# A change to a kernel

A Trainium2 kernel in raw Bass. Each change is traced through the code before it is run; then its result is given, and at the end why.

## The inputs

From the reference program:

~~~python
D_MODEL = 1024
BATCH = 1
SEQ = 256
DEPTH = 2
MEM_LEN = 256
EPS = 1e-6
ROPE_THETA = 10000.0
A_HEADS = D_MODEL // 128
A_HEAD_DIM = 64
A_WIDTH = A_HEADS * A_HEAD_DIM
MOBA_BLOCK = 256
MOBA_TOPK = 3
MOBA_QCHUNK = 32
B_HEADS = D_MODEL // 128
B_NOPE = 64
B_ROPE = 32
B_VDIM = 64
B_Q_LORA = 3 * D_MODEL // 8
B_KV_LORA = D_MODEL // 4
B_WIDTH = B_HEADS * B_VDIM
ATTN_QBLOCK = 128
X_HEADS = 4
X_HEAD_DIM = 128
X_WIDTH = X_HEADS * X_HEAD_DIM
D_FF = ((8 * D_MODEL // 3 + 255) // 256) * 256
IN_WIDTH = 3 * A_WIDTH + B_Q_LORA + B_KV_LORA + B_ROPE + 2 * D_MODEL
kernel_name = "hybrid_moba_mla_gated_trunk"
F32 = jnp.float32
_drawn_inputs = setup_inputs
def setup_inputs(seed: int = 0) -> dict:
    key = jax.random.key(seed)
    ks = jax.random.split(key, 24)
    out_scale = (2 * DEPTH) ** -0.5
    def dense(k, shape, fan_in, scale=1.0):
        return jax.random.normal(k, shape, F32) * (scale * fan_in ** -0.5)
    def gain(k, shape):
        return 1.0 + 0.05 * jax.random.normal(k, shape, F32)
    L = DEPTH
    offsets = jax.random.randint(ks[2], (BATCH,), 0, 1024, dtype=jnp.int32)
    positions = offsets[:, None] + jnp.arange(SEQ, dtype=jnp.int32)[None, :]
    return {
        "x": jax.random.normal(ks[0], (BATCH, SEQ, D_MODEL), F32),
        "mem": jax.random.normal(ks[1], (BATCH, MEM_LEN, D_MODEL), F32),
        "positions": positions,
        "norm_mix": gain(ks[3], (L, D_MODEL)),
        "w_in": dense(ks[4], (L, D_MODEL, IN_WIDTH), D_MODEL),
        "q_lat_norm": gain(ks[5], (L, B_Q_LORA)),
        "w_uq": dense(ks[6], (L, B_Q_LORA, B_HEADS * (B_NOPE + B_ROPE)), B_Q_LORA),
        "kv_lat_norm": gain(ks[7], (L, B_KV_LORA)),
        "w_ukv": dense(ks[8], (L, B_KV_LORA, B_HEADS * (B_NOPE + B_VDIM)), B_KV_LORA),
        "w_branch_a": dense(ks[9], (L, A_WIDTH, D_MODEL), A_WIDTH),
        "w_branch_b": dense(ks[10], (L, B_WIDTH, D_MODEL), B_WIDTH),
        "w_out": dense(ks[11], (L, D_MODEL, D_MODEL), D_MODEL, out_scale),
        "norm_xattn": gain(ks[12], (L, D_MODEL)),
        "norm_mem": gain(ks[13], (L, D_MODEL)),
        "w_xq": dense(ks[14], (L, D_MODEL, X_WIDTH), D_MODEL),
        "w_xkv": dense(ks[15], (L, D_MODEL, 2 * X_WIDTH), D_MODEL),
        "w_xo": dense(ks[16], (L, X_WIDTH, D_MODEL), X_WIDTH, out_scale),
        "norm_ffn": gain(ks[17], (L, D_MODEL)),
        "w_gate_up": dense(ks[18], (L, D_MODEL, 2 * D_FF), D_MODEL),
        "w_down": dense(ks[19], (L, D_FF, D_MODEL), D_FF, out_scale),
        "norm_final": gain(ks[20], (D_MODEL,)),
    }
def setup_inputs(seed=0):
    import zlib
    import numpy as np
    out = dict(_drawn_inputs(seed))
    spreads = {}
    factors = {'norm_mix': 6.069,
     'q_lat_norm': 8.0,
     'kv_lat_norm': 8.0,
     'norm_xattn': 8.0,
     'norm_mem': 8.0}
    for name, (base, spread) in spreads.items():
        noise = np.random.default_rng([zlib.crc32(name.encode()), seed]).standard_normal(out[name].shape)
        drawn = base * np.exp(spread * noise) if base else spread * noise
        out[name] = __import__('jax').numpy.asarray(drawn.astype(out[name].dtype))
    for name, factor in factors.items():
        out[name] = (out[name] * factor).astype(out[name].dtype)
    return out
~~~

## The kernel

This version passes the check below. Parts that the changes do not touch are left out, as marked.

~~~python
from contextlib import ExitStack
import math
import numpy as np
import concourse.bass as bass
from concourse import mybir
F32 = mybir.dt.float32
F32R = mybir.dt.float32r
BF16 = mybir.dt.bfloat16
I32 = mybir.dt.int32
ALU = mybir.AluOpType
ACT = mybir.ActivationFunctionType
AX = mybir.AxisListType
P = 128
D = 1024
T = 256
TT = T // P
DEPTH = 2
DC = D // P
EPS = 1e-6
THETA = 10000.0
HA, DA = 8, 64
HB, NOPE, ROPE, VB = 8, 64, 32, 64
DB = NOPE + ROPE
QL, KL = 384, 256
LAT = QL + KL + ROPE
ZC = (QL + KL) // P
HX, DX = 4, 128
FF = 2816
FS = 256
NSLICE = FF // FS
HEADS = HA + HB
ALL_HEADS = HEADS + HX
SCALE_A = DA ** -0.5
SCALE_B = DB ** -0.5
SCALE_X = DX ** -0.5
MASKED = -1e30
Z_BANK = (6, 7, 0, 1, 2)
SPLIT = 2048
# ... lines 39 to 46 stand in the diff
G_MIX, G_X, G_MEM, G_FFN, G_LAT = 0, DC, 2 * DC, 3 * DC, 4 * DC
GAINS = G_LAT + ZC
# ... lines 49 to 58 left out
def tile_cut(n):
    if n in (T_LAT, T_LAT + 1):
        return 3, LAT
    if n == T_LAT + 2:
        return 2, LAT
    if T_UQ <= n < T_UKV:
        return 3, 384
    if n == T_UKV:
# ... lines 67 to 73 stand in the diff
    return s // 2 if s < HA else s - HA // 2
def last_head(u):
    return 2 * u + 1 if u < HA // 2 else u + HA // 2
class Steps:
    def __init__(self, eng, sem):
        self.eng, self.sem, self.base, self.n = eng, sem, 0, 0
    def start(self, base):
        self.base, self.n = base, 0
    def done(self, ins):
        self.n += 1
# ... lines 84 to 90 stand in the diff
        def sem(name):
            return ctx.enter_context(nc.semaphore(name))
        raw = [sb(f"raw{i}", [P, SPLIT]) for i in range(SLOTS)]
        w_hi = [sb(f"w_hi{i}", [P, SPLIT], F32R) for i in range(SLOTS)]
        w_lo = [sb(f"w_lo{i}", [P, SPLIT], F32R) for i in range(SLOTS)]
        x = sb("x", [P, DC, T])
        h_hi = sb("h_hi", [P, DC, T], F32R)
        h_lo = sb("h_lo", [P, DC, T], F32R)
        mem = sb("mem", [P, DC, T])
        m_hi = sb("m_hi", [P, DC, T], F32R)
# ... lines 101 to 106 stand in the diff
        q_b = sb("q_b", [P, TT, HB, DB])
        k_b = sb("k_b", [P, TT, HB, DB])
# ... lines 109 to 114 left out
        o_hi, o_lo = oz[:, 0, :, :], oz[:, 1, :, :]
        region = sb("region", [P, 16, T])
        flat = region[:, :, :].rearrange("p a b -> p (a b)")
        z = flat[:, 0:TT * LAT].rearrange("p (t n) -> p t n", t=TT)
        z_sq = flat[:, TT * LAT:TT * LAT + TT * (QL + KL)].rearrange("p (t n) -> p t n", t=TT)
        gate = region
# ... lines 121 to 127 stand in the diff
        prob = [sb(f"prob{i}", [P, 3 * P]) for i in range(2)]
        prob_t = [sb(f"prob_t{i}", [P, 3 * P]) for i in range(2)]
# ... lines 130 to 134 left out
        rstd_row = rstd_both[:, 0:T]
        rstd_col = rstd_both[:, T:T + TT]
        mem_rstd = sb("mem_rstd", [P, T + TT])
        mem_row, mem_col = mem_rstd[:, 0:T], mem_rstd[:, T:T + TT]
# ... lines 139 to 145 stand in the diff
        pos_f = sb("pos_f", [P, TT])
        angle, turns, trig = (q_b[:, :, :, :].rearrange("p t h n -> p (t h n)")[:, 192 * i:192 * i + 192]
# ... lines 148 to 152 left out
        ident = sb("ident", [P, P])
        ident_h = sb("ident_h", [P, P], BF16)
        mask = sb("mask", [P, P], BF16)
        mean_of = sb("mean_of", [P, P])
        ps = ctx.enter_context(nc.psum_tensor("ps", [P, 8, 512], F32))
        raw_landed = [sem(f"raw_landed{i}") for i in range(SLOTS)]
        w_hi_done = sem("w_hi_done")
        w_lo_done = sem("w_lo_done")
        tile_used = sem("tile_used")
        x_loaded = sem("x_loaded")
        mem_loaded = sem("mem_loaded")
        const_loaded = sem("const_loaded")
        consts_made = sem("consts_made")
# ... lines 166 to 171 stand in the diff
        gains_ready = sem("gains_ready")
        rope_mul = sem("rope_mul")
        rope_sum = sem("rope_sum")
# ... lines 175 to 198 left out
        o_lo_done = sem("o_lo_done")
# ... lines 200 to 209 left out
        g_scaled = sem("g_scaled")
        g_tanh = sem("g_tanh")
        hidden_gated = sem("hidden_gated")
# ... lines 213 to 227 stand in the diff
        @block.sync
        def _(sp):
# ... lines 230 to 236 left out
            def source(n):
# ... lines 238 to 261 left out
                if n < T_XO:
                    return xkv_v, 4 * (n - T_XV), half
                if n < T_FFN:
# ... lines 265 to 278 stand in the diff
                    sp.wait_ge(w_lo_done, l * TILES + n + 1)
                    load(l, n + SLOTS)
                with sp.Fori(0, LOOPS) as k:
                    for j in range(3):
                        sp.wait_ge(w_lo_done, l * TILES + k * 3 + (T_LOOP - SLOTS + j + 1))
                        slot = (T_LOOP + j) % SLOTS
                        if j == 1:
                            src = down_v[l, :, bass.ds(k * 2 + 2, 2), :]
                            dst = with_slots[slot].rearrange("p (c n) -> p c n", c=2)
                        else:
# ... lines 289 to 304 stand in the diff
        @block.gpsimd
        def _(pool):
            step = Steps(pool, pool_step)
# ... lines 308 to 316 left out
            def add_squares(src, ready, done):
                for p in range(4):
                    ready(p)
                    pair = src[:, 2 * p:2 * p + 2, :].rearrange("p c t -> p (c t)")
                    step.done(nc.gpsimd.tensor_tensor(temp[:, p, :], pair, pair, ALU.mult))
                    if p:
                        last = nc.gpsimd.tensor_tensor(temp[:, 0, :], temp[:, 0, :], temp[:, p, :], ALU.add)
# ... lines 324 to 331 stand in the diff
                add_squares(x, lambda p: pool.wait_ge(x_ready, l * 12 + p + 1), sums_ready)
                for i in range(4):
                    pool.wait_ge(rope_mul, l * 4 + i + 1)
                    out = (q_a, k_a)[i // 2][:, i % 2, :]
# ... lines 336 to 341 stand in the diff
                for t in range(TT):
                    last = nc.gpsimd.tensor_tensor(k_b[:, t, :, NOPE:DB],
                                                   ka[:, t, :].unsqueeze(1).broadcast_to([P, HB, ROPE]),
                                                   kb[:, t, :].unsqueeze(1).broadcast_to([P, HB, ROPE]), ALU.add)
                last.then_inc(kpe_sum, 1)
                for i in range(4):
                    pool.wait_ge(qb_mul, l * 4 + i + 1)
                    half, t = divmod(i, 2)
                    a = temp[:, 1 + i // 2, 256 * (i % 2):256 * (i % 2) + 128].rearrange("p (h n) -> p h n", h=4)
                    b = temp[:, 1 + i // 2, 256 * (i % 2) + 128:256 * (i % 2) + 256]\
# ... lines 352 to 369 stand in the diff
                    act.wait_ge(tile_used, l * TILES + (n - SLOTS + 2))
                elif n == 2:
                    act.wait_ge(tile_used, l * TILES + 1)
# ... lines 373 to 382 stand in the diff
                for c in chunks:
                    if c % 2 == 0:
                        act.wait_ge(x_ready, l * 12 + 4 * norm + c // 2 + 1)
                    nc.scalar.activation(h_hi[:, c, :], x[:, c, :], ACT.Copy,
                                         scale=gain[:, g0 + c:g0 + c + 1]).then_inc(h_hi_done, 1)
# ... lines 388 to 407 left out
            def merge_split(l, p):
                act.wait_ge(merge_ready, l * 4 + p + 1)
                nc.scalar.activation(h_hi[:, 2 * p:2 * p + 2, :], gate[:, 2 * p:2 * p + 2, :],
                                     ACT.Copy).then_inc(merge_hi, 1)
# ... lines 412 to 427 stand in the diff
                                             scale=rstd_col[:, t:t + 1]).then_inc(lat_copied, 1)
                split(l, T_V + 2)
# ... lines 430 to 533 left out
                with act.Fori(0, LOOPS) as k:
                    def loop_split(j):
# ... lines 536 to 538 left out
                        act.wait_ge(tile_used, l * TILES + k * 3 + (n - SLOTS + 2))
                        nc.scalar.activation(w_hi[slot][:, :], raw[slot][:, :], ACT.Copy).then_inc(w_hi_done, 1)
                    hidden_split(l * NSLICE + k + 1)
                    loop_split(0)
# ... lines 543 to 550 stand in the diff
            V = nc.vector
            def split(l, n):
                dve.wait_ge(w_hi_done, l * TILES + n + 1)
                c, m = tile_cut(n % TILES)
                V.tensor_tensor(w_lo[n % SLOTS][:, 0:c * m], raw[n % SLOTS][:, 0:c * m],
                                w_hi[n % SLOTS][:, 0:c * m].bitcast(F32), ALU.subtract).then_inc(w_lo_done, 1)
# ... lines 557 to 571 left out
            dve.wait_ge(act_step, 2)
            for c_t, s_t, f0, m in ((cos_a, sin_a, 0, 32), (cos_b, sin_b, 32, 16)):
                V.tensor_copy(c_t[:, :, 0:m], trig[:, 1, :, f0:f0 + m])
                V.tensor_copy(c_t[:, :, m:2 * m], trig[:, 1, :, f0:f0 + m])
# ... lines 576 to 581 stand in the diff
                n = src.shape[-1]
                v, t = work[:, 0:n], work[:, n:2 * n]
                step.done(V.tensor_scalar(v, src, EPS, None, ALU.add))
                step.done(V.tensor_scalar(y.bitcast(I32), v.bitcast(I32), -0.5, float(0x5F3759DF), ALU.mult, ALU.add))
                for i in range(3):
                    step.done(V.tensor_tensor(t, y, y, ALU.mult))
                    step.done(V.scalar_tensor_tensor(out=t, in0=t, scalar=-0.5, in1=v, op0=ALU.mult, op1=ALU.mult))
                    last = V.scalar_tensor_tensor(out=y, in0=t, scalar=1.5, in1=y, op0=ALU.add, op1=ALU.mult)
                    if i < 2:
# ... lines 591 to 601 stand in the diff
                for c in chunks:
                    dve.wait_ge(h_hi_done, l * 24 + 8 * norm + c + 1)
                    V.scalar_tensor_tensor(out=h_lo[:, c, :], in0=x[:, c, :], scalar=gain[:, g0 + c:g0 + c + 1],
                                           in1=h_hi[:, c, :].bitcast(F32), op0=ALU.mult,
                                           op1=ALU.subtract).then_inc(h_lo_done, 1)
# ... lines 607 to 652 left out
            def add_to_x(pair, b, factor):
                V.scalar_tensor_tensor(out=x[:, 2 * pair:2 * pair + 2, :], in0=banks(b), scalar=factor,
                                       in1=x[:, 2 * pair:2 * pair + 2, :], op0=ALU.mult,
                                       op1=ALU.add).then_inc(x_ready, 1)
# ... lines 657 to 667 left out
            def hidden_scale(b):
                V.tensor_tensor(ff_g, banks(b), wide(rstd_row[:, :], 2), ALU.mult).then_inc(g_scaled, 1)
            def hidden_gate(i):
                dve.wait_ge(g_tanh, i + 1)
# ... lines 672 to 693 stand in the diff
                step.done(last)
                used(l, T_Q + 1)
# ... lines 696 to 701 left out
                rope_a(l, 3)
# ... lines 703 to 708 stand in the diff
                rstd(lat_rstd[:, :, :].rearrange("p t n -> p (t n)"), lat_ms[:, :, :].rearrange("p t n -> p (t n)"),
                     work).then_inc(lat_rstd_ready, 1)
# ... lines 711 to 749 left out
                for s in range(HEADS):
# ... lines 751 to 754 left out
                    if s % 2 == 0:
# ... lines 756 to 762 stand in the diff
                        head_norm(l, s)
                        dve.wait_ge(m_hi_done, l * 8 + g + 1)
                        V.scalar_tensor_tensor(out=m_lo[:, g, :], in0=mem[:, g, :],
                                               scalar=gain[:, G_MEM + g:G_MEM + g + 1],
                                               in1=m_hi[:, g, :].bitcast(F32), op0=ALU.mult,
# ... lines 768 to 773 stand in the diff
                    used(l, T_XK + j)
                    V.tensor_tensor(xk[:, 2 * j:2 * j + 2, :], banks(2 + j), wide(mem_row[:, :], 2),
                                    ALU.mult).then_inc(xk_copied, 1)
# ... lines 777 to 800 left out
                for j, b in enumerate(((4, 5), (6, 7), (0, 1), (2, 3))):
                    used(l, T_OUT + j)
                    add_to_x(j, b, 0.5)
                    if j < 3:
# ... lines 805 to 814 stand in the diff
                    step.done(V.reciprocal(row_inv[j][:, :], row_sum[j][:, :]))
                    for t in range(TT):
                        last = V.tensor_scalar(xp[j][:, t, :], xp[j][:, t, :], row_inv[j][:, t:t + 1], None, ALU.mult)
                    last.then_inc(prob_ready, 1)
# ... lines 819 to 835 left out
                for r in range(2):
                    dve.wait_ge(o_hi_done, l * 10 + 8 + r + 1)
                    V.tensor_tensor(o_lo[:, 2 * r:2 * r + 2, :], banks(4 + r),
                                    o_hi[:, 2 * r:2 * r + 2, :].bitcast(F32), ALU.subtract).then_inc(o_lo_done, 1)
                split(l, T_XO + 2)
                used(l, T_XO)
                add_to_x(0, 6, 1.0)
# ... lines 843 to 862 stand in the diff
                hidden_scale(4)
# ... lines 864 to 867 left out
                with dve.Fori(0, LOOPS) as k:
# ... lines 869 to 877 left out
                    dve.wait_ge(tile_used, l * TILES + k * 3 + (T_LOOP + 2))
                    hidden_scale(4)
# ... lines 880 to 900 stand in the diff
            def cut(n):
                c, m = tile_cut(n)
                hi = w_hi[n % SLOTS][:, 0:c * m].rearrange("p (c n) -> p c n", c=c)
                lo = w_lo[n % SLOTS][:, 0:c * m].rearrange("p (c n) -> p c n", c=c)
                return hi, lo
# ... lines 906 to 919 left out
            def three(out, hi, lo, c, col, ah, al, begin, end, open_bank=False):
                wh, wl = hi[:, c, col:col + P], lo[:, c, col:col + P]
# ... lines 922 to 935 stand in the diff
                for c in range(DC):
# ... lines 937 to 940 left out
            def halves(b):
                return [ps[:, b, 0:T], ps[:, b, T:2 * T]]
            def split_done(l, n):
# ... lines 944 to 958 stand in the diff
                    pe.wait_ge(qb_copied, l * 4 + 4)
# ... lines 960 to 992 left out
            def attend(l, s):
                pe.wait_ge(prob_copied, l * ALL_HEADS + s + 1)
                r = s // 2
                if r >= 2 and s % 2 == 0:
                    pe.wait_ge(o_lo_done, l * 10 + r - 1)
                part = slice(64 * (s % 2), 64 * (s % 2) + 64)
                v = [v_a[:, t, DA * s:DA * s + DA] if s < HA else v_b[:, t, s - HA, :] for t in range(TT)]
                mm(ps[part, r % 2, 0:T], v[0], prob_t[s % 2][:, 0:T], start=True, stop=False)
# ... lines 1001 to 1007 stand in the diff
                    split_done(l, T_Q + i)
                    hi, lo = cut(T_Q + i)
                    for c in range(4):
                        h_ready(l, 0, 4 * i + c)
                        for t in range(TT):
                            ah = h_hi[:, 4 * i + c, t * P:t * P + P]
                            al = h_lo[:, 4 * i + c, t * P:t * P + P]
                            mm(ps[:, 4 + t, :], ah, hi[:, c, :], start=(i + c == 0), stop=False)
# ... lines 1016 to 1033 stand in the diff
                             i == 1).then_inc(tile_used, 1)
                    if i == 0:
                        pe.wait_ge(lat_copied, l * 4 + 4)
                        pe.wait_ge(rope_mul, l * 4 + 4)
# ... lines 1038 to 1089 left out
                for j, bank in enumerate((4, 6, 0, 2)):
                    split_done(l, T_OUT + j)
                    as_chunks_come(T_OUT + j, h_hi, h_lo, [ps[:, bank, 0:T], ps[:, bank + 1, 0:T]],
                                   lambda c: pe.wait_ge(merge_lo, l * 4 + max(2, c // 2 + 1))
                                   if j == 0 and c % 2 == 0 else None).then_inc(tile_used, 1)
                for j, bank in enumerate((4, 6)):
                    split_done(l, T_XQ + j)
# ... lines 1097 to 1104 stand in the diff
                        ins = mm(ps[:, j, t * T:t * T + T], xq[:, j, t * P:t * P + P], xk[:, j, :], start=True,
                                 stop=True)
                    ins.then_inc(scored, 1)
# ... lines 1108 to 1118 left out
                def x_attend(j):
# ... lines 1120 to 1125 left out
                    ins.then_inc(attended, 1)
                x_turn(0)
                for j in range(HX):
# ... lines 1129 to 1155 stand in the diff
                pe.wait_ge(a_lo_done, l * NSLICE + 1)
                down((T_FFN + 3) % SLOTS, first=True).then_inc(tile_used, 1)
                split_done(l, T_FFN + 4)
                by_feature(T_FFN + 4, h_hi, h_lo, halves(5)).then_inc(tile_used, 1)
                with pe.Fori(0, LOOPS) as k:
                    pe.wait_ge(w_lo_done, l * TILES + k * 3 + (T_LOOP + 1))
                    pe.wait_ge(g_scaled, l * NSLICE + k + 2)
                    by_feature(T_LOOP, h_hi, h_lo, halves(4)).then_inc(tile_used, 1)
                    pe.wait_ge(w_lo_done, l * TILES + k * 3 + (T_LOOP + 2))
                    pe.wait_ge(a_lo_done, l * NSLICE + k + 2)
# ... lines 1166 to 1175 stand in the diff
    def columns(g, chunks):
        g = np.asarray(g)
        g = g.reshape(g.shape[:-1] + (chunks, P))
        return np.moveaxis(g, -1, 0)
# ... lines 1180 to 1186 stand in the diff
        "xT": np.asarray(inputs["x"])[0].T, "memT": np.asarray(inputs["mem"])[0].T,
        "positions": np.asarray(inputs["positions"]).reshape(TT, P).T, "freqs": np.tile(freq, (P, 1)), "gains": gains,
# ... lines 1189 to 1191 left out
        arrays[n] = np.asarray(inputs[n])
    arrays = {n: np.ascontiguousarray(a) for n, a in arrays.items()}
# ... lines 1194 to 1200 stand in the diff
~~~

## The check

Each version is built for the chip and then run in the instruction-level simulator with its race detector on. The run must end, and the outputs must be finite and agree with the reference within bounds. A version can fail by a data race, a semaphore race, a deadlock, NaN or inf, wrong values, a read of memory that it has not written, or a refusal by the build. The simulator fills memory that was never written with NaN and refuses most reads of bytes that still belong to an earlier tile. The race detector takes semaphore waits and drains, with what follows from them, as order. Queue order serves between TensorE's matmuls and transposes, except in the row-tile case below; on another engine it does not order a compute instruction's write after an earlier compute instruction's read, whatever the distance. It also counts as data races, when nothing orders them, two engines on one PSUM bank and 32-partition quadrant, reads included; two matmuls from different row tiles of one tiling mode into one bank and quadrant; and two Pool instructions in which different Q7 cores both read or both write the same 16 partitions, the cores being counted from each operand's start partition. A wait on an engine's compute instruction covers its earlier compute instructions. Most reads of SBUF or PSUM bytes last written under another tensor's name are refused, padding included.

## Change 1, to the kernel above

~~~diff
--- before.py
+++ after.py
@@ -39,8 +39,9 @@
 T_Q, T_K, T_LAT, T_V, T_UQ, T_UKV, T_GATE = 0, 2, 4, 7, 9, 11, 12
 T_XK, T_BRANCH, T_OUT, T_XQ, T_XV, T_XO, T_FFN = 20, 22, 26, 30, 32, 34, 36
 T_LOOP = T_FFN + 5
-LOOPS = NSLICE - 2
-T_LAST = T_LOOP + 3 * LOOPS
+LOOPS = NSLICE - 3
+T_END = T_LOOP + 3 * LOOPS
+T_LAST = T_END + 3
 TILES = T_LAST + 1
 SLOTS = 3
 assert TILES % SLOTS == 0 and T_LOOP % SLOTS == 2
@@ -67,7 +68,7 @@
         return 2, 1024
     if n < T_UQ or T_BRANCH <= n < T_OUT or T_XV <= n < T_FFN:
         return 4, 512
-    if n == T_FFN + 3 or n == T_LAST:
+    if n in (T_FFN + 3, T_LAST - 1, T_LAST):
         return 2, D
     return 8, 256
 def turn_of(s):
@@ -84,7 +85,7 @@
         ins.then_inc(self.sem, 1)
         self.eng.wait_ge(self.sem, self.base + self.n)
 def trunk(nc, xT, memT, positions, freqs, gains, w_in, w_uq, w_ukv, w_branch_a, w_branch_b, w_out,
-          w_xq, w_xkv, w_xo, w_gate_up, w_down, outT):
+          w_xq, w_xkv, w_xo, w_gate_up, w_down, out):
     with ExitStack() as ctx:
         def sb(name, shape, dt=F32):
             return ctx.enter_context(nc.sbuf_tensor(name, shape, dt))
@@ -101,6 +102,8 @@
         m_lo = sb("m_lo", [P, DC, T], F32R)
         a_hi = m_hi[:, 0:2, :]
         a_lo = m_lo[:, 0:2, :]
+        a_hi_last = m_hi[:, 2:4, :]
+        a_lo_last = m_lo[:, 2:4, :]
         q_a = sb("q_a", [P, TT, HA * DA])
         k_a = sb("k_a", [P, TT, HA * DA])
         v_a = sb("v_a", [P, TT, HA * DA])
@@ -121,7 +124,8 @@
         xp = [region[:, 2 * j:2 * j + 2, :] for j in range(HX)]
         xpt = [region[:, 8 + 2 * j:10 + 2 * j, :] for j in range(2)]
         ff_g, ff_t, ff_m = (region[:, 2 * j:2 * j + 2, :] for j in range(3))
-        y = region[:, 0:8, :]
+        x_gain = region[:, 0:8, :]
+        y = flat[:, 8 * T:16 * T].rearrange("p (t n) -> p t n", t=TT)
         temp = sb("temp", [P, 4, 512])
         square_sum = sb("square_sum", [P, T])
         qk_t = [sb(f"qk_t{i}", [P, 4 * P]) for i in range(2)]
@@ -139,7 +143,7 @@
         x_scale = sb("x_scale", [P, TT])
         lat_ms = sb("lat_ms", [P, TT, 2])
         lat_rstd = sb("lat_rstd", [P, TT, 2])
-        gain_all = sb("gain_all", [P, DEPTH * GAINS + DC])
+        gain_all = sb("gain_all", [P, (DEPTH + 1) * GAINS])
         gain = sb("gain", [P, GAINS])
         freq = sb("freq", [P, 48])
         pos_i = sb("pos_i", [P, TT], I32)
@@ -166,6 +170,7 @@
         x_ready = sem("x_ready")
         h_hi_done = sem("h_hi_done")
         h_lo_done = sem("h_lo_done")
+        pair_done = sem("pair_done")
         sums_ready = sem("sums_ready")
         stat_done = sem("stat_done")
         rstd_ready = sem("rstd_ready")
@@ -213,15 +218,17 @@
         hidden_ready = sem("hidden_ready")
         a_hi_done = sem("a_hi_done")
         a_lo_done = sem("a_lo_done")
-        final_sums = sem("final_sums")
+        final_squared = sem("final_squared")
+        final_scaled = sem("final_scaled")
+        final_turned = sem("final_turned")
         final_stat = sem("final_stat")
-        y_ready = sem("y_ready")
+        y_ready = [sem("y_ready_act"), sem("y_ready_dve")]
         stored = sem("stored")
         pool_step = sem("pool_step")
         dve_step = sem("dve_step")
         act_step = sem("act_step")
-        DVE_STEPS = 2 + 2 * ALL_HEADS + 4 + 1 + NSLICE + 4 * 10
-        POOL_STEPS = 3 * 7
+        DVE_STEPS = 2 + 2 * ALL_HEADS + 4 + 1 + NSLICE + 5 * 10
+        POOL_STEPS = 4 * 7
         def wide(row, n):
             return row.unsqueeze(1).broadcast_to([P, n, T])
         block = ctx.enter_context(nc.Block())
@@ -265,14 +272,17 @@
                     return xo_v, 0, 512 * (n - T_XO)
                 return {T_FFN: (gu_v, 0, 0), T_FFN + 1: (gu_v, 0, FF), T_FFN + 2: (gu_v, 0, FS),
                         T_FFN + 3: (down_v, 0, 0), T_FFN + 4: (gu_v, 0, FF + FS),
-                        T_LAST: (down_v, 2 * (NSLICE - 1), 0)}[n]
+                        T_END: (gu_v, 0, FS * (NSLICE - 1)), T_END + 1: (gu_v, 0, FF + FS * (NSLICE - 1)),
+                        T_END + 2: (down_v, 2 * (NSLICE - 2), 0), T_LAST: (down_v, 2 * (NSLICE - 1), 0)}[n]
             def load(l, n):
                 w, c0, col = source(n)
                 c, m = tile_cut(n)
                 dst = raw[n % SLOTS][:, 0:c * m].rearrange("p (c n) -> p c n", c=c)
                 sp.dma_start(dst, w[l, :, c0:c0 + c, col:col + m]).then_inc(raw_landed[n % SLOTS], 16)
-            for n in range(SLOTS):
-                load(0, n)
+            load(0, 0)
+            sp.dma_start(x[:, :, :], xT.rearrange("(c p) t -> p c t", p=P)).then_inc(x_loaded, 16)
+            load(0, 1)
+            load(0, 2)
             with_slots = [raw[i][:, :] for i in range(SLOTS)]
             with sp.Fori(0, DEPTH) as l:
                 for n in range(T_LOOP - SLOTS):
@@ -289,16 +299,18 @@
                             src = gu_v[l, :, :, bass.ds(k * FS + (2 * FS + (FF if j else 0)), FS)]
                             dst = with_slots[slot].rearrange("p (c n) -> p c n", c=8)
                         sp.dma_start(dst, src).then_inc(raw_landed[slot], 16)
-                sp.wait_ge(w_lo_done, l * TILES + T_LAST - SLOTS + 1)
-                load(l, T_LAST)
+                for n in range(T_END, TILES):
+                    sp.wait_ge(w_lo_done, l * TILES + n - SLOTS + 1)
+                    load(l, n)
                 following = (l + 1) % DEPTH
                 for n in range(SLOTS):
                     sp.wait_ge(w_lo_done, l * TILES + T_LAST - 1 + n)
                     load(following, n)
             for j in range(4):
-                sp.wait_ge(y_ready, 2 * j + 2)
-                sp.dma_start(outT.rearrange("(c p) t -> p c t", p=P)[:, 2 * j:2 * j + 2, :],
-                             y[:, 2 * j:2 * j + 2, :]).then_inc(stored, 16)
+                t, half = divmod(j, 2)
+                sp.wait_ge(y_ready[half], t + 1)
+                sp.dma_start(out[t * P:t * P + P, 512 * half:512 * half + 512],
+                             y[:, t, 512 * half:512 * half + 512]).then_inc(stored, 16)
             for i in range(SLOTS):
                 sp.wait_ge(raw_landed[i], 16 * (DEPTH * (TILES // SLOTS) + 1))
             sp.wait_ge(stored, 64)
@@ -324,8 +336,8 @@
                         step.done(last)
                 nc.gpsimd.tensor_tensor(square_sum[:, :], temp[:, 0, 0:T], temp[:, 0, T:2 * T],
                                         ALU.add).then_inc(done, 1)
-            add_squares(mem, lambda p: pool.wait_ge(mem_loaded, 16), sums_ready)
-            pool.wait_ge(stat_done, 1)
+            pool.wait_ge(x_loaded, 16)
+            pool.sem_inc(x_ready, 4)
             start = step.n
             with pool.Fori(0, DEPTH) as l:
                 step.start(l * POOL_STEPS + start)
@@ -336,6 +348,9 @@
                     a = temp[:, 2 * (i % 2), :]
                     b = temp[:, 2 * (i % 2) + 1, :]
                     nc.gpsimd.tensor_tensor(out, a, b, ALU.add).then_inc(rope_sum, 1)
+                pool.wait_ge(stat_done, l * 4 + 1)
+                pool.wait_ge(rope_sum, l * 4 + 4)
+                add_squares(mem, lambda p: pool.wait_ge(mem_loaded, 16), sums_ready)
                 pool.wait_ge(kpe_mul, l + 1)
                 ka = temp[:, 0, 0:64].rearrange("p (t n) -> p t n", t=TT)
                 kb = temp[:, 0, 64:128].rearrange("p (t n) -> p t n", t=TT)
@@ -352,18 +367,21 @@
                         .rearrange("p (h n) -> p h n", h=4)
                     nc.gpsimd.tensor_tensor(q_b[:, t, 4 * half:4 * half + 4, NOPE:DB], a, b,
                                             ALU.add).then_inc(qb_sum, 1)
+                for n in range(T_GATE + 2, T_XK + 2):
+                    pool.wait_ge(w_hi_done, l * TILES + n + 1)
+                    pool.wait_ge(w_lo_done, l * TILES + n)
+                    c, m = tile_cut(n)
+                    nc.gpsimd.tensor_tensor(w_lo[n % SLOTS][:, 0:c * m], raw[n % SLOTS][:, 0:c * m],
+                                            w_hi[n % SLOTS][:, 0:c * m].bitcast(F32),
+                                            ALU.subtract).then_inc(w_lo_done, 1)
                 add_squares(x, lambda p: pool.wait_ge(x_ready, l * 12 + 4 + p + 1), sums_ready)
                 add_squares(x, lambda p: pool.wait_ge(x_ready, l * 12 + 8 + p + 1), sums_ready)
             assert step.n == POOL_STEPS, step.n
-            step.start(DEPTH * POOL_STEPS + start)
-            add_squares(x, lambda p: pool.wait_ge(x_ready, DEPTH * 12 + p + 1), final_sums)
         @block.scalar
         def _(act):
-            act.dma_start(x[:, :, :], xT.rearrange("(c p) t -> p c t", p=P)).then_inc(x_loaded, 16)
             act.dma_start(gain_all[:, :], gains).then_inc(const_loaded, 16)
             act.dma_start(freq[:, :], freqs).then_inc(const_loaded, 16)
             act.dma_start(pos_i[:, :], positions).then_inc(const_loaded, 16)
-            act.dma_start(mem[:, :, :], memT.rearrange("(c p) t -> p c t", p=P)).then_inc(mem_loaded, 16)
             def split(l, n):
                 act.wait_ge(raw_landed[n % SLOTS], (l * (TILES // SLOTS) + n // SLOTS + 1) * 16)
                 if n >= SLOTS:
@@ -373,10 +391,11 @@
                 c, m = tile_cut(n % TILES)
                 nc.scalar.activation(w_hi[n % SLOTS][:, 0:c * m], raw[n % SLOTS][:, 0:c * m],
                                      ACT.Copy).then_inc(w_hi_done, 1)
+            act.wait_ge(act_step, 1)
+            nc.scalar.activation(trig[:, :, :, :], angle[:, :, :, :], ACT.Sin).then_inc(act_step, 1)
             split(0, 0)
             split(0, 1)
-            act.wait_ge(act_step, 1)
-            nc.scalar.activation(trig[:, :, :, :], angle[:, :, :, :], ACT.Sin).then_inc(act_step, 1)
+            act.dma_start(mem[:, :, :], memT.rearrange("(c p) t -> p c t", p=P)).then_inc(mem_loaded, 16)
             def used(l, n):
                 act.wait_ge(tile_used, l * TILES + n + 2)
             def h_split(l, norm, chunks, g0):
@@ -412,16 +431,16 @@
             def hidden_tanh(i):
                 act.wait_ge(g_scaled, i + 1)
                 nc.scalar.activation(ff_t, ff_g, ACT.Tanh, scale=0.5).then_inc(g_tanh, 1)
-            def hidden_split(i):
+            def hidden_split(i, dst=a_hi):
                 act.wait_ge(hidden_ready, i + 1)
-                nc.scalar.activation(a_hi, ff_m, ACT.Copy).then_inc(a_hi_done, 1)
+                nc.scalar.activation(dst, ff_m, ACT.Copy).then_inc(a_hi_done, 1)
             with act.Fori(0, DEPTH) as l:
                 act.wait_ge(gains_ready, l + 1)
                 h_split(l, 0, range(DC), G_MIX)
                 for n in range(T_LAT + 3):
                     split(l, n + 2)
                 used(l, T_LAT + 2)
-                act.wait_ge(rstd_ready, l * 3 + 2)
+                act.wait_ge(rstd_ready, l * 4 + 1)
                 for t in range(TT):
                     for i in range(2):
                         nc.scalar.activation(z[:, t, 336 * i:336 * i + 336], ps[:, 2 * t + i, 0:336], ACT.Copy,
@@ -543,8 +562,22 @@
                     hidden_tanh(l * NSLICE + k + 2)
                     loop_split(1)
                     loop_split(2)
-                hidden_split(l * NSLICE + (NSLICE - 1))
+                hidden_split(l * NSLICE + (NSLICE - 2))
+                split(l, T_END + 2)
+                hidden_tanh(l * NSLICE + (NSLICE - 1))
+                split(l, T_END + 3)
+                hidden_split(l * NSLICE + (NSLICE - 1), a_hi_last)
+                split(l, TILES)
                 split(l, TILES + 1)
+            for p in range(4):
+                act.wait_ge(x_ready, DEPTH * 12 + p + 1)
+                nc.scalar.activation(temp[:, p, :].rearrange("p (c t) -> p c t", c=2), x[:, 2 * p:2 * p + 2, :],
+                                     ACT.Square).then_inc(final_squared, 1)
+            act.wait_ge(final_stat, 2)
+            for t in range(TT):
+                act.wait_ge(final_turned, t + 1)
+                nc.scalar.activation(y[:, t, 0:512], ps[:, 4 + 2 * t, :], ACT.Copy,
+                                     scale=rstd_col[:, t:t + 1]).then_inc(y_ready[0], 1)
         @block.vector
         def _(dve):
             step = Steps(dve, dve_step)
@@ -576,6 +609,7 @@
                 V.tensor_scalar(s_t[:, :, 0:m], trig[:, 0, :, f0:f0 + m], -1.0, None, ALU.mult)
                 last = V.tensor_copy(s_t[:, :, m:2 * m], trig[:, 0, :, f0:f0 + m])
             step.done(last)
+            V.tensor_copy(gain[:, :], gain_all[:, 0:GAINS]).then_inc(gains_ready, 1)
             split(0, 0)
             split(0, 1)
             def rstd(y, src, work):
@@ -591,11 +625,6 @@
                         step.done(last)
                 return last
             work = temp[:, 2:4, :].rearrange("p a b -> p (a b)")
-            dve.wait_ge(stat_done, 1)
-            rstd(mem_rstd[:, :], ps[:, 0, 0:T + TT], q_b[:, :, :, :].rearrange("p t h n -> p (t h n)")[:, 768:1536])\
-                .then_inc(rstd_ready, 1)
-            dve.wait_ge(x_loaded, 16)
-            dve.sem_inc(x_ready, 4)
             def used(l, n):
                 dve.wait_ge(tile_used, l * TILES + n + 2)
             def h_split(l, norm, chunks, g0):
@@ -672,22 +701,21 @@
                 step.done(V.scalar_tensor_tensor(out=ff_m, in0=ff_t, scalar=1.0, in1=ff_g, op0=ALU.add,
                                                  op1=ALU.mult))
                 V.tensor_tensor(ff_m, ff_m, wide(rstd_row[:, :], 2), ALU.mult).then_inc(hidden_gated, 1)
-            def hidden_times_up(i):
+            def hidden_times_up(i, hi=a_hi, lo=a_lo):
                 dve.wait_ge(hidden_gated, i + 1)
                 V.tensor_tensor(ff_m, ff_m, banks(5), ALU.mult).then_inc(hidden_ready, 1)
                 dve.wait_ge(a_hi_done, i + 1)
-                V.tensor_tensor(a_lo, ff_m, a_hi.bitcast(F32), ALU.subtract).then_inc(a_lo_done, 1)
+                V.tensor_tensor(lo, ff_m, hi.bitcast(F32), ALU.subtract).then_inc(a_lo_done, 1)
             start = step.n
             with dve.Fori(0, DEPTH) as l:
                 step.start(l * DVE_STEPS + start)
-                V.tensor_copy(gain[:, :], gain_all[:, bass.ds(l * GAINS, GAINS)]).then_inc(gains_ready, 1)
                 dve.wait_ge(gains_ready, l + 1)
                 h_split(l, 0, range(DC), G_MIX)
                 split(l, 2)
                 split(l, 3)
-                dve.wait_ge(stat_done, l * 3 + 2)
+                dve.wait_ge(stat_done, l * 4 + 1)
                 rstd(rstd_both[:, :], ps[:, 0, 0:T + TT], work).then_inc(rstd_ready, 1)
-                dve.wait_ge(rstd_ready, l * 3 + 2)
+                dve.wait_ge(rstd_ready, l * 4 + 1)
                 for t in range(TT):
                     V.tensor_scalar(cos_ar[:, t, :], cos_a[:, t, :], rstd_col[:, t:t + 1], None, ALU.mult)
                     last = V.tensor_scalar(sin_ar[:, t, :], sin_a[:, t, :], rstd_col[:, t:t + 1], None, ALU.mult)
@@ -703,6 +731,9 @@
                 split(l, 6)
                 split(l, 7)
                 split(l, 8)
+                dve.wait_ge(stat_done, l * 4 + 2)
+                rstd(mem_rstd[:, :], ps[:, 4, 0:T + TT], work).then_inc(rstd_ready, 1)
+                dve.wait_ge(rstd_ready, l * 4 + 2)
                 split(l, 9)
                 dve.wait_ge(lat_squared, l * 4 + 4)
                 dve.wait_ge(rope_sum, l * 4 + 4)
@@ -756,7 +787,6 @@
                         if g >= 1:
                             gate_scale(l, g - 1)
                         head_norm(l, s)
-                        split(l, T_GATE + 2 + g)
                         if g >= 1:
                             o_pair(l, g - 1)
                     else:
@@ -768,6 +798,7 @@
                                                op1=ALU.subtract).then_inc(m_lo_done, 1)
                 prob_copy(l, HEADS - 1)
                 gate_scale(l, 7)
+                dve.wait_ge(w_lo_done, l * TILES + T_XK + 2)
                 split(l, T_XK + 2)
                 o_pair(l, HEADS // 2 - 1)
                 for j in range(2):
@@ -805,10 +836,10 @@
                         split(l, T_OUT + 3 + j)
                 h_split(l, 1, range(DC), G_X)
                 split(l, T_XQ + 2)
-                dve.wait_ge(stat_done, l * 3 + 3)
+                dve.wait_ge(stat_done, l * 4 + 3)
                 step.done(rstd(rstd_col, ps[:, 0, T:T + TT], work))
                 V.tensor_scalar(x_scale[:, :], rstd_col[:, :], SCALE_X, None, ALU.mult).then_inc(rstd_ready, 1)
-                dve.wait_ge(rstd_ready, l * 3 + 3)
+                dve.wait_ge(rstd_ready, l * 4 + 3)
                 split(l, T_XQ + 3)
                 def x_norm(j):
                     dve.wait_ge(exp_done, l * ALL_HEADS + HEADS + j + 1)
@@ -843,20 +874,23 @@
                 add_to_x(1, 7, 1.0)
                 split(l, T_XO + 3)
                 h_split(l, 2, range(4), G_FFN)
+                dve.wait_ge(pair_done, l * 4 + 1)
+                add_to_x(2, 0, 1.0)
+                h_split(l, 2, range(4, 6), G_FFN)
                 used(l, T_XO + 1)
-                add_to_x(2, 0, 1.0)
                 add_to_x(3, 1, 1.0)
-                h_split(l, 2, range(4, DC), G_FFN)
+                h_split(l, 2, range(6, DC), G_FFN)
+                dve.wait_ge(h_lo_done, l * 24 + 24)
+                V.tensor_copy(gain[:, :], gain_all[:, bass.ds(l * GAINS + GAINS, GAINS)]).then_inc(gains_ready, 1)
                 split(l, T_FFN + 2)
-                dve.wait_ge(stat_done, l * 3 + 4)
+                dve.wait_ge(stat_done, l * 4 + 4)
                 rstd(rstd_row, ps[:, 4, 0:T], work).then_inc(rstd_ready, 1)
-                dve.wait_ge(rstd_ready, l * 3 + 4)
+                dve.wait_ge(rstd_ready, l * 4 + 4)
                 used(l, T_FFN)
                 hidden_scale((6, 7))
                 hidden_gate(l * NSLICE)
                 split(l, T_FFN + 3)
                 used(l, T_FFN + 1)
-                dve.wait_ge(rstd_ready, l * 3 + 4)
                 hidden_times_up(l * NSLICE)
                 split(l, T_FFN + 4)
                 used(l, T_FFN + 2)
@@ -880,21 +914,36 @@
                     loop_split(1)
                     hidden_gate(l * NSLICE + k + 2)
                     loop_split(2)
-                assert step.n == 1 and done + LOOPS == DVE_STEPS, (step.n, done + LOOPS, DVE_STEPS)
-                used(l, T_LAST - 1)
-                hidden_times_up(l * NSLICE + (NSLICE - 1))
+                assert step.n == 1 and done + LOOPS + 1 == DVE_STEPS, (step.n, done + LOOPS + 1, DVE_STEPS)
+                step.start(l * DVE_STEPS + (start + done + LOOPS))
+                used(l, T_END - 1)
+                hidden_times_up(l * NSLICE + (NSLICE - 2))
+                split(l, T_END + 2)
+                used(l, T_END)
+                hidden_scale(4)
+                split(l, T_END + 3)
+                hidden_gate(l * NSLICE + (NSLICE - 1))
+                used(l, T_END + 1)
+                hidden_times_up(l * NSLICE + (NSLICE - 1), a_hi_last, a_lo_last)
+                split(l, TILES)
                 split(l, TILES + 1)
+                for p in range(3):
+                    dve.wait_ge(pair_done, l * 4 + 2 + p)
+                    add_to_x(p, p, 0.5)
                 used(l, T_LAST)
-                for p in range(4):
-                    add_to_x(p, p, 0.5)
+                add_to_x(3, 3, 0.5)
+            dve.wait_ge(gains_ready, DEPTH + 1)
+            dve.wait_ge(x_ready, (DEPTH + 1) * 12 - 8)
+            for c in range(DC):
+                V.tensor_scalar(x_gain[:, c, :], x[:, c, :], gain[:, c:c + 1], None, ALU.mult).then_inc(final_scaled, 1)
+            step.start(DEPTH * DVE_STEPS + start)
             dve.wait_ge(final_stat, 1)
-            step.start(DEPTH * DVE_STEPS + start)
-            rstd(rstd_row, ps[:, 4, 0:T], work).then_inc(final_stat, 1)
+            rstd(rstd_col, ps[:, 0, 0:TT], work).then_inc(final_stat, 1)
             dve.wait_ge(final_stat, 2)
-            for c in range(DC):
-                V.scalar_tensor_tensor(out=y[:, c, :], in0=x[:, c, :],
-                                       scalar=gain_all[:, DEPTH * GAINS + c:DEPTH * GAINS + c + 1],
-                                       in1=rstd_row[:, :], op0=ALU.mult, op1=ALU.mult).then_inc(y_ready, 1)
+            for t in range(TT):
+                dve.wait_ge(final_turned, t + 1)
+                V.tensor_scalar(y[:, t, 512:1024], ps[:, 5 + 2 * t, :], rstd_col[:, t:t + 1], None,
+                                ALU.mult).then_inc(y_ready[1], 1)
         @block.tensor
         def _(pe):
             mm = nc.tensor.matmul
@@ -922,14 +971,14 @@
                 mm(out, wh, ah, start=begin, stop=False, skip_group_check=open_bank)
                 mm(out, wh, al, start=False, stop=False, skip_group_check=open_bank)
                 return mm(out, wl, ah, start=False, stop=end, skip_group_check=open_bank)
-            def by_feature(n, a_hi, a_lo, outs, before=None):
+            def by_feature(n, a_hi, a_lo, outs, done_half=False):
                 hi, lo = cut(n)
                 chunks = tile_cut(n)[0]
                 for j, out in enumerate(outs):
                     for c in range(chunks):
-                        if before and j == 0:
-                            before(c)
                         ins = three(out, hi, lo, c, P * j, a_hi[:, c, :], a_lo[:, c, :], c == 0, c == chunks - 1)
+                    if done_half and j == 1:
+                        ins.then_inc(pair_done, 1)
                 return ins
             def as_chunks_come(n, a_hi, a_lo, outs, before):
                 hi, lo = cut(n)
@@ -944,15 +993,15 @@
                 pe.wait_ge(w_lo_done, l * TILES + n + 1)
             def h_ready(l, norm, c):
                 pe.wait_ge(h_lo_done, l * 24 + 8 * norm + c + 1)
-            def statistics(sums, value, b, done, row=True, col=True):
-                pe.wait_ge(sums, value)
+            def statistics(value, b, row=True, col=True):
+                pe.wait_ge(sums_ready, value)
                 if row:
                     ins = mm(ps[:, b, 0:T], mean_of[:, :], square_sum[:, :], start=True, stop=True)
                 if col:
                     for t in range(TT):
                         ins = mm(ps[:, b, T + t:T + t + 1], square_sum[:, t * P:t * P + P], mean_of[:, 0:1],
                                  start=True, stop=True)
-                ins.then_inc(done, 1)
+                ins.then_inc(stat_done, 1)
             def turn_head(l, u):
                 if u == 0:
                     pe.wait_ge(rope_sum, l * 4 + 4)
@@ -1001,7 +1050,6 @@
                 mm(ps[part, r % 2, P:T], v[1], prob_t[s % 2][:, T:T + P], start=False,
                    stop=True).then_inc(attended, 1)
             pe.wait_ge(consts_made, 1)
-            statistics(sums_ready, 1, 0, stat_done)
             pe.sem_inc(tile_used, 1)
             with pe.Fori(0, DEPTH) as l:
                 for i in range(2):
@@ -1016,18 +1064,20 @@
                             mm(ps[:, 4 + t, :], ah, lo[:, c, :], start=False, stop=False)
                             ins = mm(ps[:, 4 + t, :], al, hi[:, c, :], start=False, stop=(i == 1 and c == 3))
                     ins.then_inc(tile_used, 1)
-                pe.wait_ge(rstd_ready, l * 3 + 1)
-                statistics(sums_ready, l * 3 + 2, 0, stat_done)
+                statistics(l * 4 + 1, 0)
                 for i in range(2):
                     split_done(l, T_K + i)
                     by_token(T_K + i, h_hi, h_lo, 4 * i, [[(6, 0, 512)], [(7, 0, 512)]], i == 0,
                              i == 1).then_inc(tile_used, 1)
-                pe.wait_ge(rstd_ready, l * 3 + 2)
+                pe.wait_ge(rstd_ready, l * 4 + 1)
                 for i in range(3):
                     split_done(l, T_LAT + i)
+                    if i == 1:
+                        pe.wait_ge(rope_mul, l * 4 + 2)
+                        statistics(l * 4 + 2, 4)
                     by_token(T_LAT + i, h_hi, h_lo, 3 * i, [[(2 * t + j, 336 * j, 336) for j in range(2)]
                                                            for t in range(TT)], i == 0, i == 2).then_inc(tile_used, 1)
-                pe.wait_ge(rope_mul, l * 4 + 2)
+                pe.wait_ge(rstd_ready, l * 4 + 2)
                 for i in range(2):
                     split_done(l, T_V + i)
                     by_token(T_V + i, h_hi, h_lo, 4 * i, [[(4, 0, 512)], [(5, 0, 512)]], i == 0,
@@ -1097,8 +1147,8 @@
                     as_chunks_come(T_XQ + j, h_hi, h_lo, [ps[:, bank, 0:T], ps[:, bank + 1, 0:T]],
                                    lambda c: h_ready(l, 1, c) if j == 0 else None).then_inc(tile_used, 1)
                     if j == 0:
-                        statistics(sums_ready, l * 3 + 3, 0, stat_done, row=False)
-                pe.wait_ge(rstd_ready, l * 3 + 3)
+                        statistics(l * 4 + 3, 0, row=False)
+                pe.wait_ge(rstd_ready, l * 4 + 3)
                 for j in range(HX):
                     pe.wait_ge(xq_copied, l * 2 + j // 2 + 1)
                     for t in range(TT):
@@ -1129,27 +1179,34 @@
                     if j + 1 < HX:
                         x_turn(j + 1)
                     x_attend(j)
-                for i, bank in enumerate((6, 0)):
-                    split_done(l, T_XO + i)
-                    pe.wait_ge(o_lo_done, l * 10 + 10)
-                    by_feature(T_XO + i, o_hi, o_lo, halves(bank) + halves(bank + 1)).then_inc(tile_used, 1)
-                def down(slot, first=False, last=False):
+                split_done(l, T_XO)
+                hi, lo = cut(T_XO)
+                for c in range(HX):
+                    pe.wait_ge(o_lo_done, l * 10 + 9 + c // 2)
+                    for j, o in enumerate(halves(6) + halves(7)):
+                        ins = three(o, hi, lo, c, P * j, o_hi[:, c, :], o_lo[:, c, :], c == 0 and j % 2 == 0,
+                                    c == HX - 1, open_bank=True)
+                ins.then_inc(tile_used, 1)
+                split_done(l, T_XO + 1)
+                by_feature(T_XO + 1, o_hi, o_lo, halves(0) + halves(1), done_half=True).then_inc(tile_used, 1)
+                def down(slot, first=False, last=False, a=(a_hi, a_lo)):
                     hi = w_hi[slot][:, :].rearrange("p (c n) -> p c n", c=2)
                     lo = w_lo[slot][:, :].rearrange("p (c n) -> p c n", c=2)
                     for m in range(DC):
                         for c in range(2):
-                            ins = three(halves(m // 2)[m % 2], hi, lo, c, P * m, a_hi_v[:, c, :], a_lo_v[:, c, :],
+                            ins = three(halves(m // 2)[m % 2], hi, lo, c, P * m, a[0][:, c, :], a[1][:, c, :],
                                         first and c == 0 and m % 2 == 0, last and c == 1, open_bank=True)
+                        if last and m in (1, 3, 5):
+                            ins.then_inc(pair_done, 1)
                     return ins
-                a_hi_v, a_lo_v = a_hi, a_lo
                 split_done(l, T_FFN)
                 h_ready(l, 2, 2)
                 as_chunks_come(T_FFN, h_hi, h_lo, [ps[:, 6, 0:T], ps[:, 7, 0:T]],
                                lambda c: h_ready(l, 2, c)).then_inc(tile_used, 1)
-                statistics(sums_ready, l * 3 + 4, 4, stat_done, col=False)
+                statistics(l * 4 + 4, 4, col=False)
                 split_done(l, T_FFN + 1)
                 by_feature(T_FFN + 1, h_hi, h_lo, halves(5)).then_inc(tile_used, 1)
-                pe.wait_ge(rstd_ready, l * 3 + 4)
+                pe.wait_ge(rstd_ready, l * 4 + 4)
                 split_done(l, T_FFN + 2)
                 by_feature(T_FFN + 2, h_hi, h_lo, halves(4)).then_inc(tile_used, 1)
                 split_done(l, T_FFN + 3)
@@ -1166,10 +1223,30 @@
                     down((T_LOOP + 1) % SLOTS).then_inc(tile_used, 1)
                     pe.wait_ge(w_lo_done, l * TILES + k * 3 + (T_LOOP + 3))
                     by_feature(T_LOOP + 2, h_hi, h_lo, halves(5)).then_inc(tile_used, 1)
+                split_done(l, T_END)
+                pe.wait_ge(g_scaled, l * NSLICE + NSLICE - 1)
+                by_feature(T_END, h_hi, h_lo, halves(4)).then_inc(tile_used, 1)
+                split_done(l, T_END + 1)
+                pe.wait_ge(hidden_ready, l * NSLICE + NSLICE - 1)
+                by_feature(T_END + 1, h_hi, h_lo, halves(5)).then_inc(tile_used, 1)
+                split_done(l, T_END + 2)
+                pe.wait_ge(a_lo_done, l * NSLICE + NSLICE - 1)
+                down((T_END + 2) % SLOTS).then_inc(tile_used, 1)
                 split_done(l, T_LAST)
                 pe.wait_ge(a_lo_done, l * NSLICE + NSLICE)
-                down(T_LAST % SLOTS, last=True).then_inc(tile_used, 1)
-            statistics(final_sums, 1, 4, final_stat, col=False)
+                down(T_LAST % SLOTS, last=True, a=(a_hi_last, a_lo_last)).then_inc(tile_used, 1)
+            for c in range(DC):
+                pe.wait_ge(final_squared, c // 2 + 1)
+                for t in range(TT):
+                    ins = mm(ps[:, 0, t:t + 1], temp[:, c // 2, (c % 2) * T + t * P:(c % 2) * T + t * P + P],
+                             mean_of[:, 0:1], start=(c + t == 0), stop=(c == DC - 1), skip_group_check=True)
+            ins.then_inc(final_stat, 1)
+            for t in range(TT):
+                for c in range(DC):
+                    pe.wait_ge(final_scaled, c + 1)
+                    ins = nc.tensor.transpose(ps[:, 4 + 2 * t + c // 4, P * (c % 4):P * (c % 4) + P],
+                                              x_gain[:, c, t * P:t * P + P], ident[:, :])
+                ins.then_inc(final_turned, 1)
 def kernel(**inputs):
     import concourse.bacc as bacc
     from concourse.bass_utils import run_bass_kernel_spmd
@@ -1180,7 +1257,8 @@
     per_layer = np.concatenate(
         [columns(inputs[n], c) for n, c in (("norm_mix", DC), ("norm_xattn", DC), ("norm_mem", DC), ("norm_ffn", DC),
                                             ("q_lat_norm", QL // P), ("kv_lat_norm", KL // P))], axis=2)
-    gains = np.concatenate([per_layer.reshape(P, DEPTH * GAINS), columns(inputs["norm_final"], DC)], axis=1)
+    gains = np.concatenate([per_layer.reshape(P, DEPTH * GAINS), columns(inputs["norm_final"], DC),
+                            np.zeros((P, GAINS - DC), np.float32)], axis=1)
     freq = np.concatenate([np.exp(np.float32(-math.log(THETA) * (2.0 / d)) * np.arange(d // 2, dtype=np.float32))
                            for d in (DA, ROPE)]).astype(np.float32)
     arrays = {
@@ -1194,7 +1272,7 @@
     nc = bacc.Bacc("TRN2", target_bir_lowering=False, num_devices=1)
     args = [nc.dram_tensor(n, a.shape, mybir.dt.from_np(a.dtype), kind="ExternalInput").ap()
             for n, a in arrays.items()]
-    out = nc.dram_tensor("outT", (D, T), F32, kind="ExternalOutput").ap()
+    out = nc.dram_tensor("out", (T, D), F32, kind="ExternalOutput").ap()
     trunk(nc, *args, out)
     r = run_bass_kernel_spmd(nc, [arrays], core_ids=[0])
-    return np.ascontiguousarray(r.results[0]["outT"].T)[None]
+    return r.results[0]["out"][None]
~~~

### Trace

1. Hunks in order.
- Constants: `LOOPS` 8, `T_END` 65, `T_LAST` 68, `TILES` 69. Cut (2, D) applies to 67 and 68.
- New views: `a_hi_last`/`a_lo_last` (m_hi/m_lo chunks 2:4), `x_gain` (region 0:8), `y` (region 8:16).
- `gain_all` grows by 29 columns, and semaphores are added.
- SP: x is loaded after tile 0; the tail loads 65 to 68; the output is stored in four pieces.
- Pool: `x_ready` +4, mem squares each layer, w_lo of tiles 14 to 21; the final sums are gone.
- ACT: Sin earlier, mem DMA later, new tail, final squares and scaling.
- DVE: mem rstd each layer, gain copied a layer ahead, new tail and ending.
- PE: mem statistics in bank 4 within T_LAT, XO chunk by chunk, `pair_done`, tail, final statistics and transposes.
- Host: gains padded, output (T, D).

2. Tile counts. T_LOOP = 41 and 41 + 24 = 65; 69 % 3 = 0 and 41 % 3 = 2, so both asserts hold. The loop covers gate/up slices 2 to 9 and down slices 1 to 8. The tail sources are gate at `FS * (NSLICE - 1)`, up at FF plus that, down at chunk 18 (slice 9) and down at chunk 20 (slice 10). All 11 slices appear once.

3. SP tail. Before the loop it loads up to tile 40, in the loop 41 to 64, then 65 to 68, each after `w_lo_done >= l * TILES + n - SLOTS + 1`. The following layer waits for 67, 68, 69, which are tiles 66, 67, 68 in slots 0, 1, 2. Each slot still gets 23 loads a layer.

4. Can the FFN tail deadlock? The full `loop_split` bodies are left out; `split(l, T_END + 2)` fits their ending at tile 66.
- PE tile 65 waits g_scaled l*11+10, given by trip k=7.
- DVE waits tile 64, multiplies and gives hidden_ready 10. ACT's `hidden_split` 9 then releases `a_lo`.
- PE tile 66 waits hidden_ready 10, so bank 5 has been read.
- ACT split 67 needs tile 64, split 68 needs 65, split 69 needs 66, split 70 needs 67. PE's down of 67 needs only a_lo_done 10 and w_lo 67.
No wait points backwards.

5. Does slice 10 overwrite `a_hi` while down 9 reads it? It writes `a_hi_last` and `a_lo_last`. Their last earlier readers are the XK/XV matmuls, long before the tile waits that ACT and DVE have passed. `ff_m` is rewritten after g_tanh 11, which follows g_scaled 11, which follows the earlier DVE read and the ACT read that DVE awaited.

6. Step counts. One rstd is 2 + 6 + 2 = 10; a layer now has five. Gates number 2 + 8 + 1 = 11. `step.start(... start + done + LOOPS)` with one more step ends at start + DVE_STEPS. Pool does four sums of 4 + 3 steps.

7. Mem sums. Pool waits stat_done l*4+1 (square_sum read) and rope_sum l*4+4 (its reads of `temp` finished). DVE's earlier use of `work` lies before rope_mul, hence covered. PE waits rope_mul l*4+2 before writing bank 4, so the q rows there have been read. Is there a cycle? The sums need rope_mul 4, which needs the T_K tiles, used before T_LAT. DVE's split 8 needs tile 5, whose statistics need nothing DVE does after `rope_a(l, 3)`. No cycle forms.

8. DVE reads bank 4 and gives rstd_ready l*4+2; PE waits for that before T_V overwrites bank 4. The later `lat_rstd` use of `work` follows `dve.wait_ge(rstd_ready, l * 4 + 2)`. square_sum's next rewrite follows kpe_mul, after DVE saw stat_done 2. The removed rstd_ready l*3+1 wait guarded bank 0's mem values, which no longer go there.

9. mem arrival. Pool waits `mem_loaded`; rstd_ready 2 and T_V carry that order towards the later mem readers in the head phase. The ACT line that reads mem is left out.

10. `w_lo_done` now has two writers. Could increments overlap? Pool at n=14 waits 14, at 21 waits 21; the count ends at 22, and DVE waits `T_XK + 2` = 22 before split 22. Each increment is chained. Slot reuse: ACT's w_hi waits for PE's use of n-3, and Pool waits w_hi. SP reloads raw only after w_lo. Pool touches SBUF only, starting at partition 0. Its write to the F32R tensor has DVE's form; the Trainium skill does not say anything about F32R outputs on Pool, so a little builder risk remains.

11. `x_ready`. Pool adds 4 after x_loaded; DVE's increments follow h chunks that ACT made after that. Totals are 16 after layer 0 and 28 after layer 1; the final waits ask 25 to 28 and 28.

12. Gains. The first copy gives 1; layer l gives l+2, after `h_lo_done` l*24+24, when ACT and DVE have read every FFN gain. The final wait is 3; the slice is 74 to 111 of 111 columns.

13. XO. o_lo_done l*10+9 admits chunks 0 and 1, l*10+10 chunks 2 and 3. In bank 6 only c=0, j=0 starts; j=1 finds clear bits and overwrites, then accumulates, as the Trainium skill's PSUM page states for `first_mm`. Do banks 6 and 7 still have readers? The x-transpose lines are left out; PE has issued every `x_attend`, so a copy it waited for would be finished. T_XO+1 signals pair_done when bank 0 is complete; DVE reads bank 0 while PE writes bank 1.

14. Last down. m = 1, 3, 5 complete banks 0, 1, 2; DVE awaits l*4+2+p, then tile 68 for bank 3. Reader and writer are in different banks.

15. Final statistics. ACT's square p follows x_ready 25+p, hence DVE's read of bank 0 precedes PE's start there. Columns 0 and 1 share one start; column 1's first product finds its bit clear. DVE overwrites `temp` only after final_stat 1, when PE has read it.

16. Final transposes. `x_gain` overwrites `ff_m`: a_lo_done, down and tile_used order that read first. Banks 4 to 7 were last read by DVE before final_scaled. ACT reads 4 and 6, DVE 5 and 7, each after final_turned t+1. `y` does not overlap `x_gain`. Each store waits the engine that wrote its half.

17. The removed `before` argument: printed callers do not pass it; left-out callers cannot be judged.

18. Weighing. No printed line leaves an access unordered. The riskiest new access is Pool's share of `w_lo` with its second writer on `w_lo_done`; `pool.wait_ge(w_lo_done, l * TILES + n)` and DVE's wait for T_XK + 2 close it. The forecast is a pass, with the remaining risk in unseen lines.

Verdict before the run: it passes the check (chance of passing: 83 in 100).

### Result

The version passed the check.

## Why change 1 passed

A near version failed with a data race:

~~~text
PsumBankConflict: PSUM bank conflict (core 0): PE WRITE(ps) and the earlier DVE READ(ps) both use PSUM bank 1, partitions 0-31, and nothing orders them: the earlier instruction is DVE instruction #888 and engine PE is only synchronized with DVE instructions through #887.
[cut]
~~~

From that version to this one:

~~~diff
--- before.py
+++ after.py
@@ -939,5 +939,5 @@
             step.start(DEPTH * DVE_STEPS + start)
             dve.wait_ge(final_stat, 1)
-            rstd(rstd_col, ps[:, 0:2, 0:1].rearrange("p t n -> p (t n)"), work).then_inc(final_stat, 1)
+            rstd(rstd_col, ps[:, 0, 0:TT], work).then_inc(final_stat, 1)
             dve.wait_ge(final_stat, 2)
             for t in range(TT):
@@ -1239,6 +1239,6 @@
                 pe.wait_ge(final_squared, c // 2 + 1)
                 for t in range(TT):
-                    ins = mm(ps[:, t, 0:1], temp[:, c // 2, (c % 2) * T + t * P:(c % 2) * T + t * P + P],
-                             mean_of[:, 0:1], start=(c == 0), stop=(c == DC - 1))
+                    ins = mm(ps[:, 0, t:t + 1], temp[:, c // 2, (c % 2) * T + t * P:(c % 2) * T + t * P + P],
+                             mean_of[:, 0:1], start=(c + t == 0), stop=(c == DC - 1), skip_group_check=True)
             ins.then_inc(final_stat, 1)
             for t in range(TT):
~~~

The place that could most easily have broken is the first final-statistics product. DVE's last reads of PSUM before it are `add_to_x(p, p, 0.5)`, one bank after another, while PE can start after `pe.wait_ge(final_squared, c // 2 + 1)`.

At c=0 that wait asks for 1. ACT's first square waits for `x_ready` 25: 4 from Pool, 12 from layer 0 and 8 earlier in layer 1 make 24, so 25 is `add_to_x(0, 0, 0.5)`. Only DVE's read of bank 0 is then known to be finished.

The line that keeps this right is `mm(ps[:, 0, t:t + 1], ...`, which puts both columns in bank 0. With `start=(c + t == 0)` the bits are cleared once. Column 1's first product finds its bit clear and overwrites, which is the PSUM page's rule.

The near version wrote `ps[:, t, 0:1]`, so t=1 at c=0 wrote bank 1. The message names bank 1, with PE synchronized through DVE #887 and the reader being #888. The reader is likely `add_to_x(1, 1, 0.5)`, whose `x_ready` 26 reaches PE only through `final_squared` 2, awaited at c=2.

The deciding rule is the checker's: two engines on one bank and quadrant need an order. The PSUM page calls the same overlap a hardware error. Neither version has a chip run here (not run).

The trace in hindsight. The forecast was right. Step 15 decided it: it ties square p to `x_ready` 25+p, so DVE's read of bank 0 precedes PE's start there, and it closes the shared bank with the single start.

Step 18 ranked Pool's share of `w_lo` as riskiest; the near version's run shows that the final statistics were the closer edge.

The result settles step 10's builder doubt about Pool's F32R output, for this build and simulator. Steps 4, 9, 13 and 17 leaned on left-out lines: the loop splits, ACT's read of mem, the x-transpose copies and the other `by_feature` callers. The pass found no fault there. The chip stays not run.

To carry over. When matmuls start as soon as the first of several PSUM reads is signalled, check for each bank they write that the awaited count covers that bank's own last reader. If columns whose accumulation groups are open at once are moved into one bank to achieve this, check that no matmul there but the first has `start`.
